# A change to a kernel

A Trainium2 kernel in raw Bass for eight cores. Each change is traced through the code before it is run; then its result is given, and at the end why.

## The inputs

From the reference program:

~~~python
D_MODEL = 2048
BATCH = 1
SEQ = 8192
DEPTH = 1
MEM_LEN = 256
HEAD_DIM = 128
N_CONV_GROUPS = 4
CONV_W = N_CONV_GROUPS * HEAD_DIM
CONV_K = 31
N_FOX_HEADS = 8
FOX_W = N_FOX_HEADS * HEAD_DIM
N_MEM_HEADS = 4
MEM_W = N_MEM_HEADS * HEAD_DIM
MIX_W = CONV_W + FOX_W + MEM_W
Q_BLOCK = 128
EPS = 1e-6
FORGET_BIAS_INIT = 2.0
SPLITS = (
    CONV_W,
    2 * CONV_W,
    3 * CONV_W,
    3 * CONV_W + FOX_W,
    3 * CONV_W + 2 * FOX_W,
    3 * CONV_W + 3 * FOX_W,
    3 * CONV_W + 3 * FOX_W + N_FOX_HEADS,
    3 * CONV_W + 4 * FOX_W + N_FOX_HEADS,
    3 * CONV_W + 4 * FOX_W + N_FOX_HEADS + MEM_W,
)
D_IN = 3 * CONV_W + 4 * FOX_W + N_FOX_HEADS + 2 * MEM_W
def setup_inputs(seed: int = 0) -> dict:
    key = jax.random.key(seed)
    ks = jax.random.split(key, 16)
    n = jax.random.normal
    f32 = jnp.float32
    return {
        "x": n(ks[0], (BATCH, SEQ, D_MODEL), f32),
        "mem": n(ks[1], (BATCH, MEM_LEN, D_MODEL), f32),
        "norm_g": 1.0 + 0.05 * n(ks[2], (DEPTH, D_MODEL), f32),
        "mem_norm_g": 1.0 + 0.05 * n(ks[3], (DEPTH, D_MODEL), f32),
        "w_in": n(ks[4], (DEPTH, D_MODEL, D_IN), f32) * D_MODEL ** -0.5,
        "b_f": FORGET_BIAS_INIT + 0.1 * n(ks[5], (DEPTH, N_FOX_HEADS), f32),
        "conv_w": n(ks[6], (DEPTH, CONV_K, CONV_W), f32) * CONV_K ** -0.5,
        "conv_b": 0.02 * n(ks[7], (DEPTH, CONV_W), f32),
        "conv_ln_g": 1.0 + 0.05 * n(ks[8], (DEPTH, CONV_W), f32),
        "conv_ln_b": 0.02 * n(ks[9], (DEPTH, CONV_W), f32),
        "w_conv_pw": n(ks[10], (DEPTH, CONV_W, CONV_W), f32) * CONV_W ** -0.5,
        "w_mem_kv": n(ks[11], (DEPTH, D_MODEL, 2 * MEM_W), f32) * D_MODEL ** -0.5,
        "w_out": n(ks[12], (DEPTH, MIX_W, D_MODEL), f32) * MIX_W ** -0.5,
        "final_g": 1.0 + 0.05 * n(ks[13], (D_MODEL,), f32),
    }
~~~

## The kernel

This version passes the check below. Parts that the changes do not touch are left out, as marked.

~~~python
from contextlib import ExitStack
import numpy as np
import ml_dtypes
import concourse.bass as bass
import concourse.mybir as mybir
from concourse.bass_utils import run_bass_kernel_spmd
F32 = mybir.dt.float32
BF16 = mybir.dt.bfloat16
AF = mybir.ActivationFunctionType
ALU = mybir.AluOpType
AX = mybir.AxisListType
NCORES = 8
S = 8192
D = 2048
NJ = 8
H = 8
DIN = 6664
EPS = 1e-6
SCALE = 128.0 ** -0.5
C_A, C_B, C_G = 0, 512, 1024
C_Q, C_K, C_V, C_F, C_FG, C_MQ, C_MG = 1536, 2560, 3584, 4608, 4616, 5640, 6152
NEG = -1.0e30
NCH = 16
LAG = 3
NPB = 6
GW = 256
WGROUPS = [("b", 0), ("a", 0), ("b", 1), ("a", 1), ("mq", 0), ("mk", 0), ("mq", 1), ("mk", 1), ("fg", 0), ("mv", 0), ("fg", 1), ("mv", 1),
           ("fg", 2), ("fg", 3), ("mg", 0), ("mg", 1), ("q", 0), ("q", 1), ("q", 2), ("q", 3), ("g", 0), ("g", 1)]
MOVING = ("fg", "mg", "mv")
VG = ((0, 384), (384, 384), (768, 264))
BASE = 16640
A_CONST = BASE
A_Q = BASE + 5120
A_WK = A_Q + 16384
A_WV = A_WK + 32768
A_X0 = A_WV + 33024
A_X1 = A_X0 + 16384
A_KT = A_X1 + 16384
A_V = A_KT + 16384
A_O = A_V + 16512
A_P = A_O + 33024
A_GT = A_P + 4096
A_YB = A_GT + 2048
A_XP = A_YB + 2048
A_SM = A_XP + 12288
A_END = 229344
class Order:
    def __init__(self, sem):
        self.sem = sem
        self.n = 0
    def inc(self, inst):
        inst.then_inc(self.sem, 1)
        self.n += 1
        return self.n
def pieces_of(c):
    g = c // 2
    live = NJ - g
    if live <= 4:
        return [(g, live)]
    a = (live + 1) // 2
    return [(g, a), (g + a, live - a)]
def ticks_of(c):
    return [(h, p, kt) for h in range(H) for p in range(len(pieces_of(c))) for kt in range(4)]
def slots_of(n):
# ... lines 65 to 71 left out
    if n == NCH:
        for j in range(NJ):
            for ncg in range(4):
                proj += [(2 * 512, ("W", j, ncg, part)) for part in range(8)]
# ... lines 76 to 82 left out
    for cost, slot in proj:
# ... lines 84 to 88 left out
        if slot[0] == "W":
            _, j, ncg, part = slot
            if (j, ncg, part) == (4, 3, 7):
                out.append(("YR", NJ - 1))
            if j == 5 and part in (3, 7):
                out.append(("YD", NJ - 1, 2 * ncg + part // 7))
            if (j, ncg, part) == (6, 1, 3):
                out.append(("Y", NJ - 1))
            if j >= 1 and (ncg, part) == (0, 5):
                out.append(("FN", j - 1))
# ... lines 99 to 123 left out
    if n == NCH:
        out.append(("FN", NJ - 1))
    return out
SLOTS = [slots_of(n) for n in range(NCH + 1)]
TICKS = [ticks_of(c) for c in range(NCH)]
TB = [sum(len(TICKS[i]) for i in range(c)) for c in range(NCH + 1)]
AB = [TB[c] // 4 for c in range(NCH + 1)]
GI = {}
# ... lines 132 to 139 left out
def ybank(g):
    return (GI[("V", 2 * g + 3, 3, 0)] if g < NJ - 1 else GI[("W", 6, 1)]) + 1
def diag_no(c, u):
    return 32 * c + sum(1 for t in TICKS[c][:u] if t[1] == 0)
def wide_no(c, u):
    n = sum(32 for i in range(c) if pieces_of(i)[0][1] > 1)
    return n + (sum(1 for t in TICKS[c][:u] if t[1] == 0) if pieces_of(c)[0][1] > 1 else 0)
def build_nc():
    nc = bass.Bass("TRN2", target_bir_lowering=False)
    def din(name, shape, dt=F32):
        return nc.dram_tensor(name, list(shape), dt, kind="ExternalInput").ap()
    x_all = din("x_all", [S, D])
    xT_d = din("x_t", [NCH, 128, 16, 512])
    x_own = din("x_own", [NJ * 128, D])
    x_halo = din("x_halo", [256, D])
    mem = din("mem", [256, D])
# ... lines 156 to 171 left out
    out = nc.dram_tensor("out", [NJ * 128, D], F32, kind="ExternalOutput").ap()
    gscr = nc.dram_tensor("gscr", [NJ, 128, 1024], BF16, kind="Internal").ap()
    ycscr = nc.dram_tensor("ycscr", [128, 4, 1024], BF16, kind="Internal").ap()
    ymscr = nc.dram_tensor("ymscr", [128, 4, 1024], BF16, kind="Internal").ap()
    es = ExitStack()
    with es:
        def sem(name):
            return es.enter_context(nc.semaphore(name))
        def at(name, shape, dt, off):
            size = int(np.prod(shape[1:])) * (4 if dt == F32 else 2)
            assert off % 32 == 0 and BASE <= off and off + size <= A_END, (name, off, size)
            return nc.alloc_sbuf_tensor_at(name, list(shape), dt, offset=off)
        def ps(scope, name, shape, dt):
            return scope.enter_context(nc.psum_tensor(name, list(shape), dt))
        def wrows(src, a, b, c0, ncols):
            return src[a * 128:b * 128, c0:c0 + ncols].rearrange("(k p) c -> p k c", p=128)
# ... lines 188 to 202 left out
        V = [at(f"V_{i}", [128, 4, H, 129], BF16, A_V + 8256 * i) for i in range(2)]
# ... lines 204 to 212 left out
        def square(e, q):
            t, half, it = q // 2, q % 2, 16 + q if q < 8 else 32 + q
            e.wait_ge(d_xp[it % 3], 16 * (it // 3 + 1))
            e.activation(out=xp[it % 3][:], in_=xp[it % 3][:], func=AF.Square,
                         accum_out=ssq[:, t // 4 % 2, 2 * (t % 4) + half:2 * (t % 4) + half + 1]).then_inc(s_xsq, 1)
        d_xT = [sem("d_xT0"), sem("d_xT1")]
        def rstd_of(e, c):
            e.wait_ge(s_ss, c + 1)
            e.activation(out=lnv[:], in_=ssum[:], func=AF.Ln, bias=cst[:, 0:1], scale=1.0 / D).then_inc(s_rl, 1)
            e.wait_ge(s_rl, c + 1)
            e.activation(out=rstd4[:, c, :], in_=lnv[:], func=AF.Exp, scale=-0.5).then_inc(s_rstd, 1)
        def sum_of(e, c):
            e.wait_ge(s_xsq, 8 * c + 8)
            s_ = ssq[:, c % 2, :].rearrange("p (i two) -> p i two", two=2)
            e.tensor_tensor(out=ssum[:], in0=s_[:, :, 0], in1=s_[:, :, 1], op=ALU.add).then_inc(s_ss, 1)
        p2 = ExitStack()
        with p2:
# ... lines 230 to 232 left out
            hb = [at(f"hb_{i}", [128, D], BF16, A_X1 + 4096 * i) for i in range(4)]
            acc = at("acc_1", [128, 4, 1024], F32, A_X1)
            ycT = at("ycT_1", [128, 4, 1024], BF16, A_X1)
            hTo = at("hTo_1", [128, 16, 1024], BF16, A_O)
            wb = [at(f"wb_{i}", [128, 16, GW], BF16, (A_KT, A_KT + 8192, A_Q, A_Q + 8192, A_X0, A_X0 + 8192)[i]) for i in range(6)]
            hTh = at("hTh_1", [128, 16, 256], BF16, A_V)
            gfs = [at(f"gfs_{i}", [128, NJ, GW], BF16, A_V + 4096 * i) for i in range(2)]
            ymem = at("ymem_1", [128, NJ, 512], BF16, A_V)
            mean = at("mean_1", [128, 1024], F32, A_WK + 28672)
            rstd = at("rstd_1", [128, 1024], F32, A_WK + 16384)
            hmT = at("hmT_1", [128, 16, 256], BF16, A_V + 8256)
            gmem = at("gmem_1", [128, NJ, 512], BF16, A_V + 8256)
            u2T = at("u2T_1", [128, 4, 1024], BF16, A_V + 8256)
            uext = at("uext_1", [128, 4, NJ, 160], F32, A_WK)
            mqT = at("mqT_1", [128, 4, 1024], BF16, A_WK + 20480)
            ymT = at("ymT_1", [128, 4, 1024], BF16, A_WK + 20480)
# ... lines 249 to 271 left out
            s_omm, s_oevA, s_oevV = sem("s_omm"), sem("s_oevA"), sem("s_oevV")
            s_cv, s_lsq, s_ls, s_lv, s_lrt = sem("s_cv"), sem("s_lsq"), sem("s_ls"), sem("s_lv"), sem("s_lrt")
            s_u2, s_mvone = sem("s_u2"), sem("s_mvone")
            s_ms, s_mex, s_mpv, s_mrec, s_ym = sem("s_ms"), sem("s_mex"), sem("s_mpv"), sem("s_mrec"), sem("s_ym")
            NTL = 12
            def tile_src(t):
                if t < 8:
                    return x_own[t * 128:(t + 1) * 128, :]
                if t < 10:
                    return x_halo[(t - 8) * 128:(t - 7) * 128, :]
                return mem[(t - 10) * 128:(t - 9) * 128, :]
            def tile_dst(t, half):
                k = slice(half * 8, half * 8 + 8)
                if t < 8:
                    return hTo[:, k, t * 128:(t + 1) * 128]
                if t < 10:
                    return hTh[:, k, (t - 8) * 128:(t - 7) * 128]
                return hmT[:, k, (t - 10) * 128:(t - 9) * 128]
            def tr_evac(t, half):
                return (s_trA if t % 2 == 0 else s_trV), (t // 2) * 2 + half + 1
            groups = WGROUPS
            accs = []
            oslots = []
            def put(kind, wi, t, qc):
                oslots.append(("A", len(accs)))
                accs.append((kind, wi, groups[wi][1] if wi is not None else 0, t, qc))
            def put_group(wi):
                kind = groups[wi][0]
                if kind in ("fg", "mg"):
                    for j in range(NJ):
                        put(kind, wi, j, 0)
                elif kind in ("mk", "mv"):
                    for t in range(2):
                        put(kind, wi, t, 0)
                else:
                    for ct in range(2):
                        for qc in range(3 if kind in "ab" else 2):
                            put(kind, wi, ct, qc)
            oslots += [("N", 0), ("N", 1), ("T", 0), ("N", 2), ("N", 3), ("T", 1), ("T", 2), ("T", 3), ("N", 4), ("N", 5)]
            put("b", 0, 0, 0)
            oslots += [("T", 4), ("N", 6)]
            put("b", 0, 1, 0)
            oslots += [("T", 5), ("N", 7)]
            put("a", 1, 0, 0)
            oslots += [("T", 6)]
            put("a", 1, 1, 0)
            oslots += [("T", 7), ("N", 8)]
            put("b", 0, 0, 1)
            oslots += [("N", 9)]
            put("b", 0, 1, 1)
            put("a", 1, 0, 1)
            oslots += [("T", 8)]
            put("a", 1, 1, 1)
            oslots += [("T", 9)]
            put("b", 2, 0, 0)
            put("b", 2, 0, 1)
            for t in range(2):
                put("b", 0, t, 2)
            for t in range(2):
                put("a", 1, t, 2)
            oslots.append(("FV", 0))
            put("b", 2, 1, 0)
            oslots += [("CV", 0, 6), ("FV", 1), ("N", 10)]
            put("b", 2, 1, 1)
            oslots += [("FV", 2), ("N", 11)]
            put("b", 2, 0, 2)
            put("b", 2, 1, 2)
            oslots += [("T", 10), ("T", 11)]
            fv, fs = 3, 0
            for t in range(2):
                for qc in range(3):
                    put("a", 3, t, qc)
                    if (t, qc) in ((0, 1), (1, 0), (1, 1)):
                        oslots.append(("FV", fv))
                        fv += 1
            for wi in range(4, 16):
                kind = groups[wi][0]
                n0 = len(oslots)
                put_group(wi)
                behind = {"mq": (1, 3), "fg": (2, 5), "mg": (2, 5)}.get(kind, ())
                if wi == 13:
                    behind = (1, 3, 5, 7)
                tail = oslots[n0:]
                del oslots[n0:]
                for n, slot in enumerate(tail):
                    oslots.append(slot)
                    if n in behind:
                        if fv < 16:
                            oslots.append(("FV", fv))
                            fv += 1
                        else:
                            oslots.append(("S0", fs))
                            fs += 1
            assert (fv, fs) == (16, 8), (fv, fs)
            oslots.append(("MS", 0))
            fk = 0
            for r in range(16):
                put("q", 16 + r // 4, r // 2 % 2, r % 2)
                oslots.append(("MP", r))
                if r % 2 == 1 and r < 15:
                    oslots.append(("MS", r // 2 + 1))
                if r == 4:
                    oslots.append(("LS",))
                if r in (5, 7):
                    for qc in range(2):
                        put("lm" if r == 5 else "lq", None, 0, qc)
                if r in (9, 11):
                    oslots.append(("SR", (r - 9) // 2))
                if r == 8:
                    oslots.append(("RS",))
                if r >= 12:
                    oslots.append(("U", r - 12))
                if r >= 10:
                    oslots.append(("FK", fk))
                    fk += 1
            for j in range(NJ):
                put("ymt", None, j, 0)
            for i in range(8):
                put("g", 20 + i // 4, i // 2 % 2, i % 2)
                oslots.append(("FK", fk))
                fk += 1
                if i < 4:
                    oslots.append(("US", i))
            for i in range(8):
                put("pw", None, i // 2, i % 2)
                if i in (3, 7):
                    oslots.append(("FK", fk))
                    fk += 1
            assert fk == 16
            wbuf = [wi % 6 if wi < 18 else wi % 2 for wi in range(len(groups))]
            wold = [max([v for v in range(wi) if wbuf[v] == wbuf[wi]], default=None) for wi in range(len(groups))]
            wfill = [sum(wbuf[v] == wbuf[wi] for v in range(wi + 1)) for wi in range(len(groups))]
            NACC = len(accs)
            last_of = [max(n for n, a in enumerate(accs) if a[1] == wi) + 1 for wi in range(len(groups))]
            ev_of = []
            nA = nV = 0
            for a in accs:
                if a[0] in ("a", "lm", "lq", "pw"):
                    nV += 1
                    ev_of.append((s_oevV, nV))
                else:
                    nA += 1
                    ev_of.append((s_oevA, nA))
            def nacc(kind):
                return max(n for n, a in enumerate(accs) if a[0] == kind) + 1
            def nev(kind):
                return ev_of[nacc(kind) - 1]
            def udst(ct, qc):
                return uext[:, ct, 4 * qc:4 * qc + 4, 32:160] if qc < 2 else uext[:, ct, :, 0:32]
            def usrc(pm_, qc):
                return pm_[:, 0:512].rearrange("p (j t) -> p j t", t=128) if qc < 2 else pm_[:, 0:256].rearrange("p (j t) -> p j t", t=32)
            KROW = [0, 1, 2, 3, 4, 5, 6, 7, 8, 9, 14, 15, 10, 11, 12, 13]
            def item_done(it):
                if it < 16:
                    return s_fdA, it + 1
                if it < 24:
                    return s_xsq, it - 16 + 1
                if it < 40:
                    return s_fdA, it - 24 + 17
                return s_xsq, it - 32 + 1
            def item_of(q):
                return 16 + q if q < 8 else 32 + q
            def ring_load(e, it, src):
                if it >= 3:
                    e.wait_ge(*item_done(it - 3))
                e.dma_start(out=xp[it % 3][:], in_=src).then_inc(d_xp[it % 3], 16)
            def x_piece(q):
                return x_all[q // 2 * 128:(q // 2 + 1) * 128, q % 2 * 1024:(q % 2 + 1) * 1024]
            def p2_sync(e):
                for t in range(NTL):
                    if t >= 4:
                        e.wait_ge(s_h, t - 3)
                    if t == 0:
                        e.dma_start(out=ident[:], in_=ident_d).then_inc(d_ident, 16)
# ... lines 446 to 465 left out
            def p2_gpsimd(e):
                def load_half(wi, h):
                    e.dma_start(out=wb[wbuf[wi]][:, 8 * h:8 * h + 8, :], in_=w_pack[wi, :, 8 * h:8 * h + 8, :]).then_inc(d_wb[wbuf[wi]][h], 16)
                def load(wi):
                    if wold[wi] is not None:
                        e.wait_ge(s_omm, last_of[wold[wi]])
                    for h in range(2):
                        load_half(wi, h)
                def load_x0(a):
                    e.dma_start(out=xT[0][:, a:a + 8, :], in_=xT_d[0, :, a:a + 8, :]).then_inc(d_xT[0], 16)
# ... lines 476 to 492 left out
            def p2_tensor(e):
                for slot in oslots:
# ... lines 495 to 532 left out
                    elif slot[0] == "A":
                        mi = slot[1]
                        kind, wi, gi, t, qc = accs[mi]
                        pm_ = pmo[mi % 4]
                        if wi is not None:
                            w_ = wb[wbuf[wi]]
                            w_t = w_[:].rearrange("p k c -> p (k c)").rearrange("p (t k c) -> p t k c", t=2, k=16)
                            d_w = d_wb[wbuf[wi]]
                            first_use = all(a[1] != wi for a in accs[:mi])
                            if kind in MOVING:
                                if first_use:
                                    e.wait_ge(d_w[0], 16 * wfill[wi])
                            elif all(a[1] != wi or a[3] != t for a in accs[:mi]):
                                e.wait_ge(d_w[t], 16 * wfill[wi])
                        if mi >= 4:
                            e.wait_ge(*ev_of[mi - 4])
                        if kind == "b" and qc < 2:
                            e.wait_ge(*tr_evac(4 * qc + 2, 1))
# ... lines 551 to 554 left out
                        if kind == "mk":
                            e.wait_ge(*tr_evac(10, 1))
                            e.wait_ge(*tr_evac(11, 1))
                        if kind == "ymt":
                            if t == 0:
                                e.wait_ge(s_ym, 32)
                            for hh in range(4):
                                inst = e.transpose(out=pm_[:].bitcast(BF16)[:, hh * 128:(hh + 1) * 128], in_=ymem[:, t, hh * 128:(hh + 1) * 128], identity=ident[:])
                        elif kind == "lm":
                            e.wait_ge(s_ls, 3)
                            inst = e.matmul(out=pm_[:], lhsT=ones_f[:], rhs=mean[:, qc * 512:(qc + 1) * 512], start=True, stop=True)
                        elif kind == "lq":
                            e.wait_ge(s_ls, 6)
                            inst = e.matmul(out=pm_[:], lhsT=ones_f[:], rhs=uflat[:, qc * 512:(qc + 1) * 512], start=True, stop=True)
                        elif kind == "pw":
# ... lines 570 to 575 left out
                        else:
                            for k in range(16):
                                if kind in MOVING and first_use and k == 8:
                                    e.wait_ge(d_w[1], 16 * wfill[wi])
                                if kind in ("fg", "mg"):
                                    inst = e.matmul(out=pm_[:, 0:GW], lhsT=hTo[:, k, t * 128:(t + 1) * 128], rhs=w_[:, k, :], start=(k == 0), stop=(k == 15))
                                elif kind == "mk":
# ... lines 583 to 591 left out
            def p2_scalar(e):
                e.wait_ge(s_cst, 3)
                for slot in oslots:
# ... lines 595 to 616 left out
                    elif slot[0] == "S0":
                        square(e, slot[1])
                    elif slot[0] == "FV":
                        k = slot[1]
                        if k in (0, 3, 7):
# ... lines 622 to 626 left out
                    elif slot[0] == "FK":
                        k = slot[1]
                        it = 24 + k
                        if k == 0:
                            e.wait_ge(s_omm, nacc("lq"))
                        if k == 8:
                            e.wait_ge(s_lv, 12)
# ... lines 634 to 638 left out
                    elif slot[0] == "LS":
                        e.wait_ge(s_cv, 124)
                        for ct in range(4):
                            e.activation(out=uflat[:, ct * 1024:(ct + 1) * 1024], in_=acc[:, ct, :], func=AF.Square).then_inc(s_lsq, 1)
                    elif slot[0] == "RS":
                        rstd_of(e, 0)
                    elif slot[0] == "SR":
                        qc = slot[1]
                        sl = slice(qc * 512, (qc + 1) * 512)
                        e.wait_ge(*ev_of[nacc("lq") - 2 + qc])
                        e.activation(out=rstd[:, sl], in_=rstd[:, sl], func=AF.Sqrt, bias=cst[:, 0:1], scale=1.0).then_inc(s_lrt, 1)
                    elif slot[0] == "US":
                        ct = slot[1]
                        if ct == 0:
                            e.wait_ge(s_ym, 32)
                            e.wait_ge(s_lv, 12)
                        e.activation(out=u2T[:, ct, :], in_=acc[:, ct, :], func=AF.Silu, bias=convp[:, 2, ct:ct + 1],
                                     scale=convp[:, 1, ct:ct + 1]).then_inc(s_u2, 1)
                    elif slot[0] == "A":
                        mi = slot[1]
                        kind, wi, gi, t, qc = accs[mi]
                        pm_ = pmo[mi % 4]
                        if kind == "lm":
                            continue
                        if kind in ("a", "lq", "pw"):
                            continue
                        e.wait_ge(s_omm, mi + 1)
                        if kind == "b":
                            inst = e.activation(out=udst(gi * 2 + t, qc), in_=usrc(pm_, qc), func=AF.Sigmoid)
                        elif kind == "g":
                            inst = e.activation(out=gconv[:, gi * 2 + t, qc * 512:(qc + 1) * 512], in_=pm_[:], func=AF.Silu)
                        elif kind == "q":
                            inst = e.activation(out=qT[:, gi * 2 + t, qc * 512:(qc + 1) * 512], in_=pm_[:], func=AF.Copy, scale=SCALE)
                        elif kind == "mq":
                            inst = e.activation(out=mqT[:, gi * 2 + t, qc * 512:(qc + 1) * 512], in_=pm_[:], func=AF.Copy, scale=SCALE)
                        elif kind == "mk":
                            inst = e.copy(out=mkT[:, gi * 2 + t, :], in_=pm_[:, 0:256])
                        elif kind == "mv":
                            e.wait_ge(s_mvone, 1)
                            inst = e.copy(out=mv[:, t, 2 * gi:2 * gi + 2, 0:128], in_=pm_[:, 0:256].rearrange("p (h d) -> p h d", d=128))
                        elif kind == "fg":
                            if gi >= 2 and t == 0:
                                e.wait_ge(d_gsp[gi % 2], 16)
                            inst = e.activation(out=gfs[gi % 2][:, t, :], in_=pm_[:, 0:GW], func=AF.Silu)
                        elif kind == "mg":
                            inst = e.activation(out=gmem[:, t, gi * GW:(gi + 1) * GW], in_=pm_[:, 0:GW], func=AF.Silu)
                        else:
                            inst = e.copy(out=ymT[:, :, t * 128:(t + 1) * 128], in_=pm_[:].bitcast(BF16)[:, 0:512].rearrange("p (h t) -> p h t", t=128))
                        inst.then_inc(s_oevA, 1)
                        if kind == "fg" and t == NJ - 1:
                            e.wait_ge(*ev_of[mi])
                            e.dma_start(out=gscr[:, :, gi * GW:(gi + 1) * GW].rearrange("j p c -> p j c"), in_=gfs[gi % 2][:]).then_inc(d_gsp[gi % 2], 16)
                        if kind == "ymt" and t == NJ - 1:
                            e.wait_ge(*ev_of[mi])
                            e.dma_start(out=ymscr, in_=ymT[:]).then_inc(d_yms, 16)
                e.wait_ge(s_oevV, nV)
                e.dma_start(out=ycscr, in_=ycT[:]).then_inc(d_ycs, 16)
            def p2_vector(e):
# ... lines 697 to 699 left out
                e.memset(mv[:], 1.0).then_inc(s_mvone, 1)
                e.wait_ge(d_grep, 16)
                cv, lv = Order(s_cv), Order(s_lv)
                def conv(n0, n1):
                    for n in range(n0, n1):
                        ct, k = n // 31, n % 31
                        a_ct = acc[:, ct, :].rearrange("p (j t) -> p j t", t=128)
                        if k == 0:
                            cv.inc(e.tensor_scalar(out=a_ct, in0=uext[:, ct, :, 2:130], scalar1=convw[:, ct, 0:1],
                                                   scalar2=convp[:, 0, ct:ct + 1], op0=ALU.mult, op1=ALU.add))
                        else:
                            e.wait_ge(s_cv, n)
                            cv.inc(e.scalar_tensor_tensor(out=a_ct, in0=uext[:, ct, :, 2 + k:130 + k], scalar=convw[:, ct, k:k + 1],
                                                          in1=a_ct, op0=ALU.mult, op1=ALU.add))
                for slot in oslots:
                    if slot[0] == "N":
                        t = slot[1]
                        x_, s_, h_ = xb[t % 4], ss[t], hb[t % 4]
                        e.wait_ge(s_rt, t + 1)
                        e.reciprocal(out=s_[:, 2:3], in_=s_[:, 1:2]).then_inc(s_rcp, 1)
                        e.wait_ge(s_rcp, t + 1)
                        if t == 10:
                            e.wait_ge(d_mg, 16)
                        e.scalar_tensor_tensor(out=h_[:], in0=x_[:], scalar=s_[:, 2:3], in1=(g_rep if t < 10 else mg_rep)[:],
                                               op0=ALU.mult, op1=ALU.mult).then_inc(s_h, 1)
                        if t == NTL - 1:
                            e.wait_ge(d_wfst, 16)
                            e.wait_ge(d_gcol, 16)
                            e.wait_ge(s_h, NTL)
                            e.tensor_tensor(out=wv[:, :, 1024:1032], in0=wfst[:], in1=g_col[:][:, :, None].to_broadcast([128, 16, 8]),
                                            op=ALU.mult).then_inc(s_wf, 1)
                    elif slot[0] == "T":
                        t = slot[1]
                        if t % 2 == 1:
                            for half in range(2):
                                e.wait_ge(s_tr, 2 * t + half + 1)
                                e.tensor_copy(out=tile_dst(t, half), in_=pTt[1][half][:]).then_inc(s_trV, 1)
                    elif slot[0] == "MP":
                        r = slot[1]
                        a, half = r // 2, r % 2
                        qc, hh = a // 4, a % 4
                        if r == 0:
                            for b in range(2):
                                e.wait_ge(d_gsp[b], 32)
                        e.wait_ge(s_mpv, r + 1)
                        e.reciprocal(out=rec[:, r % 2, :], in_=pam[r % 2][:, 0:258].rearrange("p (i d) -> p i d", d=129)[:, :, 128]).then_inc(s_mrec, 1)
                        e.wait_ge(s_mrec, r + 1)
                        for i in range(2):
                            j = 4 * qc + 2 * half + i
                            e.scalar_tensor_tensor(out=ymem[:, j, hh * 128:(hh + 1) * 128], in0=pam[r % 2][:, i * 129:i * 129 + 128],
                                                   scalar=rec[:, r % 2, i:i + 1], in1=gmem[:, j, hh * 128:(hh + 1) * 128],
                                                   op0=ALU.mult, op1=ALU.mult).then_inc(s_ym, 1)
                    elif slot[0] == "CV":
                        e.wait_ge(d_convw, 32)
                        e.wait_ge(*ev_of[max(m for m, a in enumerate(accs) if a[:2] == ("a", 1))])
                        conv(slot[1], slot[2])
                    elif slot[0] == "RS":
                        sum_of(e, 0)
                    elif slot[0] == "SR":
                        qc = slot[1]
                        sl = slice(qc * 512, (qc + 1) * 512)
                        e.wait_ge(s_lrt, qc + 1)
                        lv.inc(e.reciprocal(out=rstd[:, sl], in_=rstd[:, sl]))
                    elif slot[0] == "U":
                        ct = slot[1]
                        if ct == 0:
                            e.wait_ge(s_lv, 4)
                            e.wait_ge(s_lsq, 4)
                        n = lv.inc(e.tensor_tensor(out=acc[:, ct, :], in0=acc[:, ct, :], in1=mean[:], op=ALU.subtract))
                        e.wait_ge(s_lv, n)
                        lv.inc(e.tensor_tensor(out=acc[:, ct, :], in0=acc[:, ct, :], in1=rstd[:], op=ALU.mult))
                    elif slot[0] == "A":
                        mi = slot[1]
                        kind, wi, gi, t, qc = accs[mi]
                        pm_ = pmo[mi % 4]
                        sl = slice(qc * 512, (qc + 1) * 512)
                        if kind == "a":
                            b_mi = accs.index(("b", wi - 1, gi, t, qc))
                            e.wait_ge(*ev_of[b_mi])
                            if gi == 1:
                                n = 3 * t + qc
                                conv(6 if n == 0 else 10 + 2 * n, 12 + 2 * n)
                            e.wait_ge(s_omm, mi + 1)
                            d = udst(gi * 2 + t, qc)
                            e.tensor_tensor(out=d, in0=usrc(pm_, qc), in1=d, op=ALU.mult).then_inc(s_oevV, 1)
                            if mi + 1 == nacc("a"):
                                e.wait_ge(*ev_of[mi])
                                conv(22, 124)
                                for ct in range(1, 4):
                                    e.wait_ge(s_cv, 124)
                                    if ct > 1:
                                        e.wait_ge(s_ls, ct - 1)
                                    e.tensor_tensor(out=mean[:], in0=acc[:, 0, :] if ct == 1 else mean[:], in1=acc[:, ct, :], op=ALU.add).then_inc(s_ls, 1)
                        elif kind == "lm":
                            e.wait_ge(s_omm, mi + 1)
                            e.tensor_scalar_mul(out=mean[:, sl], in0=pm_[:], scalar1=1.0 / 512).then_inc(s_oevV, 1)
                            e.wait_ge(*ev_of[mi])
                            lv.inc(e.tensor_tensor(out=rstd[:, sl], in0=mean[:, sl], in1=mean[:, sl], op=ALU.mult))
                            if qc == 1:
                                for ct in range(1, 4):
                                    e.wait_ge(s_lsq, ct + 1)
                                    if ct > 1:
                                        e.wait_ge(s_ls, 2 + ct)
                                    e.tensor_tensor(out=uflat[:, 0:1024], in0=uflat[:, 0:1024], in1=uflat[:, ct * 1024:(ct + 1) * 1024],
                                                    op=ALU.add).then_inc(s_ls, 1)
                        elif kind == "lq":
                            e.wait_ge(s_lv, qc + 1)
                            e.wait_ge(s_omm, mi + 1)
                            e.scalar_tensor_tensor(out=rstd[:, sl], in0=pm_[:], scalar=1.0 / 512, in1=rstd[:, sl],
                                                   op0=ALU.mult, op1=ALU.subtract).then_inc(s_oevV, 1)
                        elif kind == "pw":
                            e.wait_ge(s_omm, mi + 1)
                            e.tensor_tensor(out=ycT[:, t, sl], in0=pm_[:], in1=gconv[:, t, sl], op=ALU.mult).then_inc(s_oevV, 1)
        p4 = ExitStack()
        with p4:
            KT = [at(f"KT_{i}", [128, H, 512], BF16, A_KT + 8192 * i) for i in range(2)]
            O = at("O_1", [128, NJ, H, 129], F32, A_O)
            P = [at(f"P_{i}", [128, 512], BF16, A_P + 1024 * i if i < 4 else A_SM + 2112 + 1024 * (i - 4)) for i in range(NPB)]
            gt = at("gt_1", [128, H, 128], BF16, A_GT)
            yb = at("yb_1", [128, H, 128], BF16, A_YB)
            zc = at("zc_1", [128, 4, H], F32, A_SM + 384)
            lce = at("lce_1", [128, 4, H], F32, A_SM + 512)
            lc = at("lc_1", [128, 4, H], F32, A_SM + 640)
            zs = at("zs_1", [128, 2, 4, H], F32, A_SM + 768)
            suf = at("suf_1", [128, 4, H], F32, A_SM + 1024)
            tmpx = at("tmpx_1", [128, H, 4], F32, A_SM + 1152)
            rest = at("rest_1", [128, H], F32, A_SM + 1280)
            fin = at("fin_1", [128, 2, H], F32, A_SM + 1312)
            fac = [at(f"fac_{i}", [128, 2, H], F32, A_SM + 1376 + 64 * i) for i in range(2)]
            bnd = [at(f"bnd_{i}", [128, 4, H], F32, A_SM + 1504 + 128 * i) for i in range(2)]
            bdg = [at(f"bdg_{i}", [128, 4, H], F32, A_SM + 1760 + 128 * i) for i in range(2)]
            yrec = at("yrec_1", [128, H], F32, A_SM + 2016)
            wo7 = at("wo7_1", [128, D], BF16, A_XP)
            xo = [at("xo_0", [128, D], F32, A_XP + 4096), at("xo_1", [128, D], F32, A_X1), at("xo_2", [128, D], F32, A_X1 + 8192)]
            yc5 = at("yc5_1", [128, 4, 1024], BF16, A_X0)
            ym5 = at("ym5_1", [128, 4, 1024], BF16, A_X0 + 8192)
            obuf = [at(f"obuf_{i}", [128, D], F32, A_WK + 8192 * i) for i in range(2)]
            fg_rep = at("fgrep_1", [128, D], F32, A_WK + 16384)
            sso = [at(f"sso_{i}", [128, 8], F32, A_SM + 2048 + 32 * i) for i in range(2)]
            wov = wv[:].rearrange("p k c -> p (k c)")[:, 0:16384].rearrange("p (k c) -> p k c", c=D)
            def wo(mt):
                if mt < 7:
                    return O[:, mt, :, :].rearrange("p h d -> p (h d)").bitcast(BF16)[:, 0:D]
                return wo7[:] if mt == 7 else wov[:, mt - 8, :]
            def ysrc(mt, j):
                if mt < 4:
                    return yc5[:, mt, j * 128:(j + 1) * 128]
                if mt < 12:
                    return qT[:, mt - 4, j * 128:(j + 1) * 128]
                return ym5[:, mt - 12, j * 128:(j + 1) * 128]
# ... lines 850 to 861 left out
            def oslot(w, s):
                if w == 4:
                    return (0, 0) if s == 0 else (1, 129 * (s - 1))
                return 0, 129 * s
            def p4_sync(e):
# ... lines 867 to 875 left out
                def load_xo(j):
                    e.dma_start(out=xo[j % 3][:], in_=x_own[j * 128:(j + 1) * 128, :]).then_inc(d_xo[j % 3], 16)
# ... lines 878 to 885 left out
                e.dma_start(out=fg_rep[:], in_=fg_rep_d).then_inc(d_fg, 16)
                for j in range(NJ):
                    for half in range(2):
                        sl = slice(half * 1024, (half + 1) * 1024)
                        e.wait_ge(s_fn, 2 * j + half + 1)
                        e.dma_start(out=out[j * 128:(j + 1) * 128, sl], in_=obuf[j % 2][:, sl]).then_inc(d_out[j % 2], 16)
                    if j + 3 < NJ:
                        load_xo(j + 3)
                for b in range(2):
                    e.wait_ge(d_out[b], 32 * (NJ // 2))
            def p4_gpsimd(e):
                e.wait_ge(s_omm, nacc("ymt"))
                e.memset(V[0][:], 1.0).then_inc(s_init, 1)
                e.wait_ge(s_omm, NACC)
# ... lines 900 to 908 left out
                def load_wo(mt, sm):
                    e.dma_start(out=wo(mt), in_=w_out[mt * 128:(mt + 1) * 128, :]).then_inc(sm, 16)
# ... lines 911 to 920 left out
            def p4_tensor(e):
                for n in range(NCH + 1):
                    x_, c = xT[n % 2], n - 1
                    for slot in SLOTS[n]:
# ... lines 925 to 991 left out
                        elif slot[0] == "W":
                            _, j, ncg, part = slot
                            gi = GI[("W", j, ncg)]
                            if part == 0:
# ... lines 996 to 1000 left out
                                if (j, ncg) == (6, 2):
                                    e.wait_ge(s_yev, NJ)
                            if (j, ncg, part) == (0, 0, 4):
                                e.wait_ge(d_wov, 16 * 8)
# ... lines 1005 to 1070 left out
            def p4_vector(e):
                zv = Order(s_zv)
                for n in range(NCH + 1):
                    c = n - 1
                    for slot in SLOTS[n]:
                        if slot[0] == "V" and slot[3] == 7:
# ... lines 1077 to 1087 left out
                            if cg == 2:
                                e.scalar_tensor_tensor(out=zc[:, i, :], in0=pm[gi % 2][:, 256:264], scalar=r_, in1=bf_rep[:],
                                                       op0=ALU.mult, op1=ALU.add).then_inc(s_z, 1)
                            nh = min(w, 384 if cg < 2 else 256) // 128
                            e.tensor_scalar_mul(out=V[n % 2][:, i, 3 * cg:3 * cg + nh, 0:128],
# ... lines 1093 to 1098 left out
                        elif slot[0] == "Z":
# ... lines 1100 to 1105 left out
                            zv.inc(e.tensor_tensor(out=tmpx[:], in0=tot.rearrange("p i h -> p h i"),
                                                   in1=nsel[:, n % 2:n % 2 + 1, :].to_broadcast([128, H, 4]), op=ALU.mult))
                            k = zv.inc(e.tensor_tensor(out=suf[:, 2, :], in0=tot[:, 2, :], in1=tot[:, 3, :], op=ALU.add))
                            e.wait_ge(s_zv, k)
                            zv.inc(e.reduce_sum(out=rest[:], in_=tmpx[:], axis=AX.X))
                            k = zv.inc(e.tensor_tensor(out=suf[:, 1, :], in0=tot[:, 1, :], in1=suf[:, 2, :], op=ALU.add))
                            e.wait_ge(s_zv, k)
                            k = zv.inc(e.tensor_tensor(out=suf[:, 0, :], in0=tot[:, 0, :], in1=suf[:, 1, :], op=ALU.add))
                            e.wait_ge(s_zv, k)
                            k = zv.inc(e.tensor_tensor(out=bnd[n % 2][:], in0=cum, in1=suf[:], op=ALU.subtract))
# ... lines 1116 to 1119 left out
                            e.wait_ge(s_zv, k)
                            k = zv.inc(e.tensor_tensor(out=bdg[n % 2][:], in0=bnd[n % 2][:], in1=rest[:, None, :].to_broadcast([128, 4, H]), op=ALU.add))
                            e.wait_ge(s_zv, k)
                            e.tensor_tensor(out=bdg[n % 2][:], in0=bdg[n % 2][:],
                                            in1=negm[:, n % 2, :][:, :, None].to_broadcast([128, 4, H]), op=ALU.add).then_inc(s_bias, 1)
                        elif slot[0] == "RS":
                            sum_of(e, slot[1])
                        elif slot[0] == "T":
                            u = slot[1]
                            if 0 <= u - LAG - 1 < len(TICKS[c]) and TICKS[c][u - LAG - 1][2] == 3:
# ... lines 1130 to 1136 left out
                                if p == 0 or w == 4:
                                    o_ = O[:, j0, h, :]
                                    f_ = fac[c % 2][:, 1 if p == 0 else 0, h:h + 1]
                                    inst = e.scalar_tensor_tensor(out=o_, in0=o_, scalar=f_, in1=po[:, 0, 0:129], op0=ALU.mult, op1=ALU.add)
                                    lo = 1
                                else:
                                    lo = 0
                                if w > lo:
                                    o_ = O[:, j0 + lo:j0 + w, h, :]
                                    bk, c0 = oslot(w, lo)
                                    i_ = po[:, bk, c0:c0 + 129 * (w - lo)].rearrange("p (j d) -> p j d", d=129)
                                    inst = e.scalar_tensor_tensor(out=o_, in0=o_, scalar=fac[c % 2][:, 0, h:h + 1], in1=i_, op0=ALU.mult, op1=ALU.add)
                                inst.then_inc(s_rs, 1)
                            if 0 <= u - 1 < len(TICKS[c]) and TICKS[c][u - 1][1] == 0:
# ... lines 1151 to 1159 left out
                        elif slot[0] == "W" and slot[3] == 7:
# ... lines 1161 to 1165 left out
                            e.wait_ge(s_mm, gi + 1)
                            e.tensor_tensor(out=xo[j % 3][:, sl], in0=pm[gi % 2][:], in1=xo[j % 3][:, sl], op=ALU.add).then_inc(s_ev, 1)
                        elif slot[0] == "FN":
                            j = slot[1]
# ... lines 1170 to 1205 left out
def prep_inputs(inputs, c):
    f32 = np.float32
    x = np.asarray(inputs["x"], f32)[0]
    tiles = [c + 8 * j for j in range(NJ)]
    x_own = np.concatenate([x[t * 128:(t + 1) * 128] for t in tiles], axis=0)
    x_halo = np.zeros((256, D), f32)
# ... lines 1212 to 1220 left out
    k = np.arange(128)
    uinc = (k[:, None] <= k[None, :]).astype(f32)
    m = np.arange(8)
    val = 128 * (m[None, :, None] - c) + k[:, None, None] - k[None, None, :]
    dmask = (val <= 0).astype(f32).astype(ml_dtypes.bfloat16)
    row = lambda v: np.ascontiguousarray(np.broadcast_to(v.astype(f32).reshape(1, 2, 4), (128, 2, 4)))
    w_in, w_mkv = np.asarray(inputs["w_in"], f32)[0], np.asarray(inputs["w_mem_kv"], f32)[0]
    first = {"mq": (w_in, C_MQ), "b": (w_in, C_B), "a": (w_in, C_A), "mk": (w_mkv, 0), "mv": (w_mkv, 512), "mg": (w_in, C_MG),
             "fg": (w_in, C_FG), "q": (w_in, C_Q), "g": (w_in, C_G)}
    w_pack = np.zeros((len(WGROUPS), 128, 16, GW), f32)
    for wi, (kind, i) in enumerate(WGROUPS):
        w_ = first[kind][0][:, first[kind][1] + i * GW:first[kind][1] + (i + 1) * GW]
        if kind in MOVING:
# ... lines 1234 to 1248 left out
def kernel(**inputs):
    nc = build_nc()
    in_maps = [prep_inputs(inputs, c) for c in range(NCORES)]
    res = run_bass_kernel_spmd(nc, in_maps, core_ids=list(range(NCORES)))
    outp = np.zeros((1, S, D), np.float32)
    for c in range(NCORES):
        o = np.asarray(res.results[c]["out"], np.float32)
        for j in range(NJ):
            t = c + 8 * j
            outp[0, t * 128:(t + 1) * 128] = o[j * 128:(j + 1) * 128]
    return outp
~~~

## The check

Each version is built for the chip and then run in the instruction-level simulator with its race detector on. The run must end, and the outputs must be finite and agree with the reference within bounds. A version can fail by a data race, a semaphore race, a deadlock, NaN or inf, wrong values, a read of memory that it has not written, or a refusal by the build. The simulator fills memory that was never written with NaN and refuses most reads of bytes that still belong to an earlier tile.

## Change 1, to the kernel above

~~~diff
--- before.py
+++ after.py
@@ -329,28 +329,26 @@
                 put("b", 0, t, 2)
             for t in range(2):
                 put("a", 1, t, 2)
-            oslots.append(("FV", 0))
             put("b", 2, 1, 0)
-            oslots += [("CV", 0, 6), ("FV", 1), ("N", 10)]
+            oslots += [("CV", 0, 6)]
             put("b", 2, 1, 1)
-            oslots += [("FV", 2), ("N", 11)]
             put("b", 2, 0, 2)
             put("b", 2, 1, 2)
-            oslots += [("T", 10), ("T", 11)]
-            fv, fs = 3, 0
+            fv, fs = 0, 0
             for t in range(2):
                 for qc in range(3):
                     put("a", 3, t, qc)
-                    if (t, qc) in ((0, 1), (1, 0), (1, 1)):
+                    if t == 0 and qc < 2:
+                        oslots.append(("N", 10 + qc))
+                    if t == 1:
                         oslots.append(("FV", fv))
                         fv += 1
+            oslots += [("T", 10), ("T", 11)]
             for wi in range(4, 16):
                 kind = groups[wi][0]
                 n0 = len(oslots)
                 put_group(wi)
-                behind = {"mq": (1, 3), "fg": (2, 5), "mg": (2, 5)}.get(kind, ())
-                if wi == 13:
-                    behind = (1, 3, 5, 7)
+                behind = {"mq": (0, 1, 2, 3), "fg": (1, 4, 7) if wi == 8 else (2, 5), "mg": (2, 5)}.get(kind, ())
                 tail = oslots[n0:]
                 del oslots[n0:]
                 for n, slot in enumerate(tail):
@@ -384,9 +382,10 @@
                 if r >= 10:
                     oslots.append(("FK", fk))
                     fk += 1
-            for j in range(NJ):
-                put("ymt", None, j, 0)
             for i in range(8):
+                if i == 1:
+                    for j in range(NJ):
+                        put("ymt", None, j, 0)
                 put("g", 20 + i // 4, i // 2 % 2, i % 2)
                 oslots.append(("FK", fk))
                 fk += 1
~~~

### Trace

1. The diff, hunk by hunk.
   - a. The FV slots that sat around `put("b", 2, 1, 0)` and `put("b", 2, 1, 1)` go away. This touches the xp ring, `s_fdA` and wv.
   - b. N 10 and N 11 move behind the accumulators a(3,0,0) and a(3,0,1). They touch hb[2], hb[3], `s_rt`, `s_rcp` and `s_h`.
   - c. T 10 and T 11 move from before group a(3) to after all six of its accumulators. They touch hb[2], hb[3], pTt, `s_tr`, `s_trV`, `s_trA` and hmT.
   - d. FV starts at 0, with three slots at t == 1. The `behind` tables change for mq, for fg at wi == 8 and for wi == 13.
   - e. The eight ymt accumulators move from before the g loop to just before its second trip. They touch pmo, ymem, ymT, `s_omm` and `s_oevA`.

2. Do the FV and S0 counts still meet `assert (fv, fs) == (16, 8)`? Group a(3) gives 3. An mq group has 2 × 2 = 4 accumulators, and (0,1,2,3) puts one slot behind each: wi 4 makes 7 and wi 6 makes 11. At wi 8 three make 14. At wi 10 two make 16. Then S0 follows: wi 12, 13, 14 and 15 give two each, which is 8. The result is (16, 8), so the assert holds.

3. Does FV fall into a cycle by coming later? `ring_load` waits `item_done(it - 3)`, so later FV slots hold back loads of the xp ring. The body of FV and the order of p2_sync after the tile loads are left out. The printed tile loads wait `s_h` at `t - 3`: for t = 11 that is 8, raised by N 7, well before any moved slot. No printed line makes an N, T or A slot wait on `s_fdA`. No cycle appears in what is printed.

4. Does N 10 still write a free hb[2]? It writes `h_ = hb[t % 4]`, so t = 10 uses hb[2], last read by the transposes of tile 6. The vector queue has passed T 7, with `e.wait_ge(s_tr, 2 * t + half + 1)` up to 16, which covers both halves of tiles 0 to 7. N 11 writes hb[3], the buffer of tile 7, under the same wait. `s_rt` 11 and 12 come from the N slots, which the scalar and vector engines walk in the same list order. N 10 and N 11 are safe.

5. Who else uses the bytes of hb[2] and hb[3]? `hb_i` stands at A_X1 + 4096·i, 2048 BF16 values = 4096 bytes each. `acc` stands at A_X1 as [128, 4, 1024] F32, so acc[:, ct] fills A_X1 + 4096·ct to + 4096·(ct + 1). Hence acc[:, 0] is hb[0], acc[:, 1] is hb[1], acc[:, 2] is hb[2] and acc[:, 3] is hb[3].

6. When does the convolution reach those bytes? `conv` has `ct, k = n // 31, n % 31`. CV does n = 0..5. The a(3) slots do 6..11, 12..13, 14..15, 16..17, 18..19 and 20..21, all in ct 0. At the last one, a(3,1,2), `if mi + 1 == nacc("a")` runs `conv(22, 124)`. There n = 31 starts ct 1, n = 62 starts ct 2 with a plain `tensor_scalar` write over hb[2], and n = 93 starts ct 3 over hb[3].

7. Are acc[:, 0] and acc[:, 1] safe over hb[0] and hb[1]? Their last tiles are 8 and 9. T 9 stays ahead of CV in the list, and the vector's wait there is `s_tr` 20, covering both. This part is closed.

8. Are the transposes of tiles 10 and 11 over before n = 62 and n = 93? Those transposes read hb[2] and hb[3] on TensorE in slots T 10 and T 11, which now stand after a(3,1,2). In the slot of a(3,1,2) the vector's waits before n = 62 are the sigmoid evacuations of b, `s_omm` at `mi + 1` for a(3,1,2), its own `ev_of[mi]`, and `s_cv` at n inside `conv`. `s_omm` at that count says the matmuls of a(3,1,2) are complete; TensorE issues the transposes of tile 10 only after them. `s_cv` is raised by the vector itself. None of these waits says anything about `s_tr`.

9. Which wait closed it formerly? In the old list T 11 stood before a(3): the vector waited `s_tr` 23 and 24 there, and only later ran `conv(22, 124)`. Now the vector meets T 11 after that whole block, so the wait comes behind the writes it used to guard. Could TensorE's own lines, left out for T, order the two? They could hold TensorE back, but the transposes follow N 10 and a(3,1,2) while the vector writes with no wait on them; a wait on the reader's side for `s_h` 11 or 12 is met earlier and cannot order a later overwrite. The skill's architecture page says that engines run in parallel and synchronize only through semaphores. The write after read on hb[2] and hb[3] is therefore unordered.

10. How do the times fall? After a(3,1,2), TensorE goes straight to tile 10, while the vector has 40 convolution steps (n = 22..61) before n = 62. The transposes probably read good data first, so the numbers may come out right; the missing order remains for the race detector.

11. Does the moved T block cause a deadlock? The vector's T 11 waits on `s_tr` 24, which TensorE raises without needing any later vector slot: pTt[1] was emptied at T 9, and pTt[0] belongs to the scalar engine's even tiles by `tr_evac`. mk waits `tr_evac(10, 1)` and `tr_evac(11, 1)`, both raised before wi 5. There is no cycle.

12. Does the ymt move hold? g at i = 0 goes first, then FK and US 0. US 0 waits `s_ym` 32 and `s_lv` 12, both from slots before the g loop, and writes u2T over gmem once all 32 products have read gmem. ymt reads ymem at A_V to A_V + 8192, below u2T at A_V + 8256. The V[0] memset waits `s_omm` at `nacc("ymt")`, which follows the new position. The pmo rotation and `ev_of` are rebuilt from `accs`. This hunk is sound on the printed lines.

13. Weighing: the counts, the ring and the ymt move close. The vector's writes of acc[:, 2] and acc[:, 3] against TensorE's reads of hb[2] and hb[3] are left without any order on every schedule, because the `s_tr` wait now stands behind them. The forecast is a data race in SBUF; wrong values would need a much slower TensorE.

Verdict before the run: it fails with a data race (chance of passing: 4 in 100).

### Result

The version failed with a data race.

~~~text
RaceCondition: Single-core race (core 0)
WRITE(acc_1_76) without proper synchronization with prior op READ(hb_2_74) which is PE instruction #545, but this WRITE is only synchronized with PE instructions through #544.
Prior Instruction I-1338 :  PE Matmult out=[dt.bfloat16@pT_0_set:[[1024, 128], [1, 128]]] in=[dt.bfloat16@ident_1_43_set:[[128, 128], [1, 128]], dt.bfloat16@hb_2_74_set:[[2048, 128], [1, 128]]] start_tensor_calc=True stop_tensor_calc=True is_transpose=True tile_size=(128, 128) tile_position=(0, 0) 
Current Instruction I-18716 : DVE TensorScalarPtr out=[dt.float32@acc_1_76_set+2048:[[4096, 128], [1, 1024]]] in=[dt.float32@uext_1_94_set+2562:[[5120, 128], [160, 8], [1, 128]], dt.float32@convw_1_103_set+62:[[124, 128], [1, 1]], dt.float32@convp_1_104_set+2:[[12, 128], [1, 1]]] op0=AluOpType.mult reverse0=False op1=AluOpType.add reverse1=False apply_transpose=False is_tensor_scalar_addr=False is_scalar_tensor_tensor=False is_tensor_tensor_scan=False negate_second_output=False  update:S[s_cv]++1
~~~

## Trying a fix

Steps 8 and 9 found it. The write at acc_1 +2048, with convw +62, is n = 62 of `conv(22, 124)`; the read of hb_2 is tile 10's transpose, PE #545. The cure puts the vector's T 11 ahead of a(3,1,2), which also orders n = 93 over hb[3].

~~~diff
--- before.py
+++ after.py
@@ -344,5 +344,6 @@
                         oslots.append(("FV", fv))
                         fv += 1
-            oslots += [("T", 10), ("T", 11)]
+                    if (t, qc) == (1, 1):
+                        oslots += [("T", 10), ("T", 11)]
             for wi in range(4, 16):
                 kind = groups[wi][0]
~~~

The vector now waits `s_tr` 23 and 24 in T 11 before a(3,1,2) runs `conv(22, 124)`, so all reads of hb[2] and hb[3] precede n = 62 and n = 93. N 10 and N 11 still come first, and no T slot needs a(3,1,2), so no cycle appears. The counts stay (16, 8). The remaining risk is a second fault behind the first, in left-out FV or FK lines or the moved ymt block. Chance of passing: 88 in 100.

The patched version passed the check.

The run confirms that the vector's T 11 wait ahead of a(3,1,2) orders the accesses, with no cycle or wrong value following in the simulator; the patched version was not run on a chip. It cures the fault and adds no wait. It gives up part of the move: T 10 and T 11 no longer stand behind all six a(3) accumulators. "no T slot needs a(3,1,2)" partly guessed at left-out T lines; the pass bears it out. The moved FV slots and the ymt move, never tested alone, are not proven separately.

## Why change 1 failed

The deciding rule, from the Trainium skill's architecture page, is that engines synchronize only through semaphores and that unsynchronized access to the same memory is a real hazard. Before the change, T 11 stood ahead of a(3), so the vector's wait for `s_tr` 24 came before its writes over hb[2] and hb[3]. On a chip TensorE could therefore transpose overwritten bytes, though 40 convolution steps ahead of the first such write make a visible error unlikely (not run).

The trace in hindsight. The forecast was right. Step 8 decided it, with steps 5 and 6 giving the overlap and the convolution step; step 9 named the displaced wait. The message confirms the pair for hb[2]; the hb[3] pair follows from the same lines but is not named. Steps 3 and 9 partly rest on left-out lines (the FV body, TensorE's T slot), and step 10's timing is a guess. The patched version keeps the moved N, FV and ymt slots and passed, so steps 2, 3, 4 and 12 stand in the simulator. It places the T block one accumulator earlier, so it does not test step 11 for the order that step 11 judged.

To carry over. When slots are reordered in a list that several engines walk, check each buffer laid over another by address: where the old tile's last user and the new owner's writer are different engines, a wait that shows, directly or through other waits, that the old tile's last use is over must still come before the new owner's first write to those bytes.
